# A change to a kernel

A Trainium2 kernel in raw Bass. Each change is traced through the code before it is run; then its result is given, and at the end why.

## The inputs

From the reference program:

~~~python
D_MODEL = 1024
BATCH = 1
SEQ = 512
DEPTH = 1
CHUNK = 64
D_MIX = D_MODEL
HEAD_DIM = 64
D_RWKV = D_MIX // 2
D_SB = D_MIX - D_RWKV
H_RWKV = D_RWKV // HEAD_DIM
H_SB = D_SB // HEAD_DIM
DECAY_LORA = 64
ICLR_LORA = 64
GATE_LORA = 128
VRES_LORA = 32
C_RWKV = 3 * D_RWKV + DECAY_LORA + ICLR_LORA + GATE_LORA
C_IN = C_RWKV + 3 * D_SB
SB_BLOCK = 128
N_EXPERTS = 32
TOP_K = 4
D_FF_EXPERT = D_MODEL
SWIGLU_ALPHA = 1.702
SWIGLU_LIMIT = 7.0
MOE_BLOCK = 128
NORM_EPS = 1e-6
GN_EPS = 1e-5 * HEAD_DIM
L2_EPS = 1e-12
CONV_WIDTH_A = D_MODEL // 2
CONV_K = 3
N_HEADS = 8
N_KV_GROUPS = 2
HEADS_PER_GROUP = N_HEADS // N_KV_GROUPS
ATTN_WIDTH = N_HEADS * HEAD_DIM
KV_WIDTH = N_KV_GROUPS * HEAD_DIM
CMP_BLOCK = 32
CMP_STRIDE = 16
SEL_BLOCK = 64
N_SEL = 16
WINDOW = 512
Q_BLOCK = 128
N_NSA_BRANCH = 3
ROPE_THETA = 10000.0
D_FF = 2816
N_MERGE = 2
EPS = 1e-6
NEG = -1e30
FORCE = 1e9
IN_COLS = sum(SPLIT_SIZES)
_drawn_inputs = setup_inputs
def setup_inputs(seed=0):
    out = dict(first_inputs(seed))
    for name, value in second_inputs(seed + 1).items():
        if name != "x":
            out[name + "_2"] = value
    return out
def setup_inputs(seed=0):
    import zlib
    import numpy as np
    out = dict(_drawn_inputs(seed))
    spreads = {}
    factors = {'norm1_g': 4.444,
     'decay_up': 2.854,
     'iclr_a0': 3.349,
     'k_k': 15.176,
     'lnx_w': 29.619,
     'lnx_b': 28.436,
     'q_norm_g': 6.024,
     'k_norm_g': 8.0,
     'sb_out_g': 18.217,
     'router_b': 15.018,
     'exp_b1': 8.0,
     'exp_b2': 25.41,
     'norm1_g_2': 3.165,
     'q_norm_g_2': 34.812,
     'k_norm_g_2': 34.208,
     'cmp_k_pe_2': 23.743,
     'cmp_v_pe_2': 33.072,
     'norm2_g_2': 15.36,
     'ffn_conv_b_2': 22.551,
     'norm2_g': 4.672}
    for name, (base, spread) in spreads.items():
        noise = np.random.default_rng([zlib.crc32(name.encode()), seed]).standard_normal(out[name].shape)
        drawn = base * np.exp(spread * noise) if base else spread * noise
        out[name] = jnp.asarray(drawn.astype(out[name].dtype))
    for name, factor in factors.items():
        out[name] = (out[name] * factor).astype(out[name].dtype)
    return out
~~~

## The kernel

This version passes the check below. Parts that the changes do not touch are left out, as marked.

~~~python
from contextlib import ExitStack
import numpy as np
import concourse.bass as bass
from concourse import mybir
ALU = mybir.AluOpType
ACT = mybir.ActivationFunctionType
AX = mybir.AxisListType
F32 = mybir.dt.float32
I32 = mybir.dt.int32
U32 = mybir.dt.uint32
BF16 = mybir.dt.bfloat16
P = 128
T = 512
D = 1024
KD = D // P
NT = T // P
# ... lines 17 to 25 left out
N_CMP = 31
# ... lines 27 to 39 left out
SG = 32
GROUPS = 3
CAP = GROUPS * SG
MAX_PASS = -(-T // CAP)
# ... lines 44 to 52 left out
    at, out = 0, {}
# ... lines 54 to 58 left out
CONST_AT, CONST_N = offsets(CONST_COLS)
def constants():
# ... lines 61 to 64 left out
    row, col = i[:, None], i[None, :]
# ... lines 66 to 92 left out
    at = CONST_AT["eps"]
# ... lines 94 to 101 left out
        self.at = {k: i for i, k in enumerate(keys)}
# ... lines 103 to 149 left out
    before = [[("gu", KF - 5, 3)] * 2, [("gu", KF - 3, 3)] * 2, [("fd", 0, 7), ("fd", 0, 3)], [("fd", 1, 7), ("fd", 1, 3)]]
# ... lines 151 to 173 left out
def program(nc, a, out):
# ... lines 175 to 194 left out
        two, high, main = (6, 2, 0) if g < GATE_PAIRS else (4, 0, 6)
# ... lines 196 to 216 left out
    with ExitStack() as ctx:
# ... lines 218 to 222 left out
        xT = sb("xT", [P, KD, T])
        hT = sb("hT", [P, KD, T])
# ... lines 225 to 232 left out
        psum = ctx.enter_context(nc.psum_tensor("psum", [P, 8 * T], F32))
        bank = [psum[:, i * T:(i + 1) * T] for i in range(8)]
# ... lines 235 to 237 left out
        def col(name, j=0):
            return vec[:, VEC_AT[name] + j:VEC_AT[name] + j + 1]
        def A(i, n=1):
            return arena[:, i * T:(i + n) * T]
        def R(i, n=1):
            return ring[:, i * T:(i + n) * T]
        ident = const("ident")
        ones = const("ones")
        head_ones = const("head_ones")
        eps = lambda j: cst[:, CONST_AT["eps"] + j:CONST_AT["eps"] + j + 1]
# ... lines 248 to 253 left out
        sq_ready, ss_done, rs_ready, h_ready = (sem(n) for n in ("sq_ready", "ss_done", "rs_ready", "h_ready"))
# ... lines 255 to 280 left out
        rows_ready, mix_mm, sum_ready, choice_chain, passed = (sem(n) for n in (
            "rows_ready", "mix_mm", "sum_ready", "choice_chain", "passed"))
        yr_in = [sem(f"yr_in{t}") for t in range(NT - 1)]
        yr_last = [sem(f"yr_last{r}") for r in range(TOP_K)]
        square2 = A(0, KD).rearrange("p (k t) -> p k t", k=KD)
        SS_BANK = (4, 0, 0, 4)
        moe_chain, pool_turn = sem("moe_chain"), sem("pool_turn")
        cw_in = sem("cw_in")
        x2_ready, sums_ready = sem("x2_ready"), sem("sums_ready")
        scaled_ready = sem("scaled_ready")
# ... lines 291 to 298 left out
        mg_ready, conv_ready, silu_ready, out_sent = (sem(n) for n in ("mg_ready", "conv_ready", "silu_ready", "out_sent"))
        zs = lambda m, n=1: A(m, n)
        q_sb, k_sb = A(14, 4).rearrange("p (c t) -> p c t", c=4), A(18, 4).rearrange("p (c t) -> p c t", c=4)
# ... lines 302 to 308 stand in the diff
        bonus = R(32, 4).rearrange("p (c t) -> p c t", c=4)
        gT = R(36, 4).rearrange("p (c t) -> p c t", c=4)
        aT = R(40, 4).rearrange("p (c t) -> p c t", c=4)
# ... lines 312 to 317 left out
        hflat = hT[:, :, :].rearrange("p k t -> p (k t)")
# ... lines 319 to 352 left out
        h2_d = nc.dram_tensor("h2_rows", (T, D), F32).ap()
        y_d = nc.dram_tensor("expert_rows", ((EXPERTS - 1) * CAP, D), F32).ap()
# ... lines 355 to 385 left out
        MIXED = GROUPS + NT + KD
# ... lines 387 to 463 left out
        before = {}
# ... lines 465 to 559 left out
        def _(sp):
# ... lines 561 to 564 left out
            for (kind, i), s, after in loads:
                if (kind, i) == ("ada", 2):
                    sp.dma_start(xT[:, :, :], a["xT"]).then_inc(x_in, 16)
# ... lines 568 to 616 left out
            passes = sp.value_load(n_pass[0:1, 0:1], min_val=1, max_val=MAX_PASS)
# ... lines 618 to 629 left out
            for r in range(TOP_K):
                sp.wait_ge(yr_last[r], passes * 16)
            for name, _ in chunks2:
# ... lines 633 to 645 left out
                elif name == "wa":
                    sp.dma_start(slot2(name, 4, D), w_a).then_inc(got, 16)
                elif name == "wb":
                    for g in range(2):
                        sp.dma_start(slot2(name, 4, D)[g * HD:(g + 1) * HD], w_b[g]).then_inc(got, 16)
# ... lines 651 to 653 left out
                elif name[0] == "w_o":
                    sp.dma_start(slot2(name, 4, D), w_o[:, 4 * name[1]:4 * name[1] + 4, :]).then_inc(got, 16)
# ... lines 656 to 666 left out
            for q in range(KD // 2):
                tile_evacuated(sp, ("fd", q, 4))
                tile_evacuated(sp, ("fd", q, 5))
                sp.dma_start(o[:, 2 * q + 1, :], xT[:, 2 * q + 1, :]).then_inc(out_sent, 16)
                tile_evacuated(sp, ("fd", q, 3))
                tile_evacuated(sp, ("fd", q, 2))
                sp.dma_start(o[:, 2 * q, :], xT[:, 2 * q, :]).then_inc(out_sent, 16)
            sp.wait_ge(out_sent, 16 * KD)
        @block.gpsimd
        def _(pool):
# ... lines 677 to 680 left out
            passes = pool.value_load(n_pass[0:1, 0:1], min_val=1, max_val=MAX_PASS)
# ... lines 682 to 692 left out
            def store(j, e):
                pool.wait_ge(ye_sb, j * EXPERTS + (e + 2))
                pool.sem_inc(pool_turn, 1)
                for q in range(QT4):
                    dst = y_rows[bass.ds(e, 1)][:, :, :, q * 256:(q + 1) * 256].rearrange("a s i n -> i (a s) n")
                    pool.dma_start(dst, Y[q * SG:(q + 1) * SG]).then_inc(y_out, 16)
# ... lines 699 to 701 left out
            y_rows = y_d.rearrange("(e s i) n -> e s i n", s=GROUPS, i=SG)
            with pool.Fori(0, passes) as j:
# ... lines 704 to 717 left out
                for i in range(NT * TOP_K):
                    if i == 11:
                        pool.wait_ge(mix_mm, j * MIXED + GROUPS)
# ... lines 721 to 728 left out
            pool.wait_ge(x2_ready, 1)
# ... lines 730 to 736 left out
        def _(act):
            chained = [0]
            def link(ins):
                chained[0] += 1
                ins.then_inc(act_chain, 1)
                act.wait_ge(act_chain, chained[0])
# ... lines 743 to 745 left out
                   .then_inc(evac[plan.bank(key)], 1)
            def square(k):
# ... lines 748 to 755 stand in the diff
                    act.activation(hT[:, k, :], hT[:, k, :], ACT.Identity, scale=gain[:, k:k + 1], bias=mod[:, shift + k:shift + k + 1])\
                       .then_inc(h_ready, 1)
# ... lines 758 to 766 left out
            def scaled(m):
                act.wait_ge(filled, plan.at["z", m] + 1)
                act.activation(zs(m), bank[plan.bank(("z", m))][:, :], ACT.Copy, scale=omu[:, m:m + 1]).then_inc(z_scaled, 1)
            def gates(c):
                take(("wag", c, 0), sigw[:, c, :], ACT.Sigmoid, bias=col("decay_w0", c))
                take(("wag", c, 1), aT[:, c, :], ACT.Sigmoid, bias=col("iclr_a0", c))
# ... lines 773 to 800 left out
            for c in range(4):
                if c == 2:
                    scaled(2)
                for k in range(NT):
                    act.activation(E2[:, c, k, :], E1[:, c, k, :], ACT.Exp, scale=DECAY_K, bias=nmids[:, c, k:k + 1])
                    act.activation(E1[:, c, k, :], E1[:, c, k, :], ACT.Exp, scale=-DECAY_K, bias=mids[:, c, k:k + 1]).then_inc(exp_ready, 1)
            act.activation(start_decay, mids, ACT.Exp)
            act.activation(small[:, 32:48], small[:, 0:16], ACT.Exp, scale=-1.0).then_inc(exp_ready, 1)
# ... lines 809 to 811 left out
            act.activation(kkr, bank[b][0:16, :], ACT.Sqrt).then_inc(evac[b], 1)
# ... lines 813 to 819 left out
            act.activation(qkr, bank[b][0:16, :], ACT.Sqrt, scale=eps(2)[0:16], bias=eps(3)[0:16]).then_inc(evac[b], 1)
# ... lines 821 to 849 left out
            for g in range(NT):
                act.wait_ge(inv_mm, 3 * NT + g + 1)
                act.activation(XTF[g][0:HD, :, HD:P], packed(bank[2 * g][0:HD, :]), ACT.Copy, scale=-1.0).then_inc(inv_sb, 1)
            def softplus(h):
# ... lines 854 to 862 left out
                for kt in range(NT):
                    act.activation(sb_e(h, kt), sb_e(h, kt), ACT.Ln, bias=1.0).then_inc(ln_ready, 1)
# ... lines 865 to 870 left out
            def take_y(t):
                act.wait_ge(filled, plan.at["yT", t] + 1)
                src = bank[plan.bank(("yT", t))]
                for c in range(4):
                    ins = act.activation(mixT(c)[:, t * P:(t + 1) * P], src[:, c * P:(c + 1) * P], ACT.Identity,
                                         scale=col("lnx_w", c), bias=col("lnx_b", c))
# ... lines 877 to 879 left out
            for h in range(NH):
                if h == NH - 2:
                    act.wait_ge(var_ready, NT)
                    act.activation(ystd, yvar, ACT.Sqrt, scale=1.0 / HD, bias=eps(1)).then_inc(std_ready, 1)
                    act.preload_act_table_set("natural_log_exp_and_others")
# ... lines 885 to 894 left out
            act.activation(ostd, ovar, ACT.Sqrt, scale=1.0 / HD, bias=eps(0)).then_inc(std_ready, 1)
            for t in range(NT):
                act.wait_ge(filled, plan.at["oT", t] + 1)
                src = bank[plan.bank(("oT", t))]
                for c in range(4):
                    ins = act.activation(mixT(4 + c)[:, t * P:(t + 1) * P], src[:, c * P:(c + 1) * P], ACT.Copy,
                                         scale=col("sb_out_g", c))
# ... lines 902 to 921 left out
            passes = act.value_load(n_pass[0:1, 0:1], min_val=1, max_val=MAX_PASS)
            def load_b1(e):
                rows = a["exp_b1"][0][bass.ds(e, 1), :].rearrange("o (m q x) -> o q m x", q=QT4, x=64)
                for q in range(QT4):
                    act.dma_start(B1_ROWS[q * SG:q * SG + 1].rearrange("p (m x) -> p m x", x=64), rows[:, q]).then_inc(b1_in, 16)
            def expert(j, e):
                it = j * EXPERTS + e
                act.wait_ge(glu_ready, it + 1)
                act.activation(SGM, G, ACT.Sigmoid, scale=1.702).then_inc(sig_ready, 1)
            with act.Fori(0, passes) as j:
# ... lines 932 to 940 left out
                for s in range(GROUPS):
                    act.wait_ge(mix_mm, j * MIXED + (s + 1))
                    act.activation(LAST_AT[s], bank[5 + s][:, :], ACT.Copy).then_inc(last_sb, 1)
# ... lines 944 to 951 stand in the diff
                    f, lo = {1: (0, 0), 6: (0, HALF), 7: (1, HALF), 4: (1, 0)}[n]
                    key = ("qk", g, n)
                    take(key, qk_tile(g, f)[:, lo:lo + HALF], ACT.Copy, bank[plan.bank(key)][:, 0:HALF])
            act.wait_ge(qn_sq, 1)
            act.activation(nmax[:, 0:48], nmax[:, 0:48], ACT.Sqrt, scale=1.0 / HD, bias=eps(0)).then_inc(qn_rt, 1)
# ... lines 957 to 965 left out
            def gate_step(g, n):
                key = ("mh", g, n)
                half = bank[plan.bank(key)][:, 0:HALF]
                low, high = slice(0, HALF), slice(HALF, T)
# ... lines 970 to 991 left out
            for i, (g, n) in enumerate(GATE_PRODUCTS):
                if i == 7:
                    act.wait_ge(kc_sq, 1)
                    act.activation(cstat[0:N_CMP, 0:2], cstat[0:N_CMP, 0:2], ACT.Sqrt, scale=1.0 / HD, bias=eps(0)[0:N_CMP]).then_inc(kc_rt, 1)
# ... lines 996 to 1086 left out
        def _(dve):
            chained = [0]
            def link(ins):
                chained[0] += 1
                ins.then_inc(dve_chain, 1)
                dve.wait_ge(dve_chain, chained[0])
# ... lines 1093 to 1167 left out
            def sum_gate_w(g):
# ... lines 1169 to 1172 left out
                yield
                dve.tensor_tensor(w_sum(g, 2), gate_w(g, 0, 0), gate_w(g, 0, 1), ALU.subtract).then_inc(sums_ready, 1)
                yield
                dve.wait_ge(sums_ready, QK_SUMS + 4 + 4 * g + 1)
                dve.tensor_tensor(w_sum(g, 1), w_sum(g, 0), gate_w(g, 0, 0), ALU.subtract).then_inc(sums_ready, 1)
                yield
                dve.wait_ge(sums_ready, QK_SUMS + 4 + 4 * g + 3)
                dve.tensor_tensor(w_sum(g, 3), gate_w(g, 1, 0), w_sum(g, 1), ALU.subtract).then_inc(sums_ready, 1)
                yield
# ... lines 1182 to 1197 left out
            def add_out(g, n):
# ... lines 1199 to 1204 left out
                x = xT[:, 2 * g + f, t * HALF:(t + 1) * HALF]
# ... lines 1206 to 1213 left out
            def add_step(g, n):
# ... lines 1215 to 1218 left out
                elif n == 3:
                    add_gate(g, 3)
# ... lines 1221 to 1235 stand in the diff
            dve.wait_ge(tables_act, 1)
            dve.tensor_tensor(cond, sigc, vec[:, VEC_AT["c"]:VEC_AT["c"] + KD], ALU.mult).then_inc(tables_dve, 1)
# ... lines 1238 to 1270 left out
            ada(0)
            ada(1)
# ... lines 1273 to 1284 stand in the diff
                dve.scalar_tensor_tensor(out=zs(m)[:, 1:T], in0=bank[b][:, 0:T - 1], scalar=col("shift_mu", m),
                                         in1=zs(m)[:, 1:T], op0=ALU.mult, op1=ALU.add).then_inc(evac[b], 1)
            def key_scale(c):
                tile_evacuated(dve, ("z", 4 + c))
                dve.tensor_scalar(kkT[:, c, :], zs(4 + c), col("k_k", c), None, ALU.mult).then_inc(kk0_ready, 1)
            def key_rate(c):
                tile_evacuated(dve, ("wag", c, 1))
                t = bonus[:, c, :]
                link(dve.tensor_scalar(t, aT[:, c, :], col("k_a", c), omka[:, c:c + 1], ALU.mult, ALU.add))
# ... lines 1294 to 1318 left out
            for c in range(4):
                tile_evacuated(dve, ("wag", c, 0))
                for k in range(NT):
                    ins = dve.tensor_tensor_scan(E1[:, c, k, :], ones, sigw[:, c, k * P:(k + 1) * P], 0.0, ALU.mult, ALU.add)
# ... lines 1323 to 1332 left out
            for c in range(4):
                tile_evacuated(dve, ("z", c))
                dve.scalar_tensor_tensor(out=bonus[:, c, :], in0=zs(c), scalar=col("r_k", c), in1=zs(4 + c),
# ... lines 1336 to 1338 left out
            dve.reciprocal(kkr, kkr).then_inc(inverse_ready, 1)
# ... lines 1340 to 1349 left out
            dve.reciprocal(qkr, qkr).then_inc(inverse_ready, 1)
# ... lines 1351 to 1478 left out
            for h in range(NH):
                for piece, step in pieces_of(h):
# ... lines 1481 to 1487 left out
                    elif h == NH - 2 and piece == "low":
                        dve.wait_ge(std_ready, 1)
                        link(dve.reciprocal(ystd, ystd))
                        for k in range(NT):
                            y = by_head(y_at(k))
                            rs = ystd[:, k * NH:(k + 1) * NH].rearrange("p (c j) -> p c j", j=2)
                            dve.tensor_tensor(y, y, rs[:, :, :, None].to_broadcast([P, 4, 2, HD]), ALU.mult).then_inc(yn_ready, 1)
# ... lines 1495 to 1502 left out
            link(dve.reciprocal(ostd, ostd))
            for t in range(NT):
                o = o_tok[:, t, :].rearrange("p (h d) -> p h d", h=NH)
                dve.tensor_tensor(o, o, ostd[:, t * NH:(t + 1) * NH, None].to_broadcast([P, NH, HD]), ALU.mult).then_inc(on_ready, 1)
            for m in range(KD):
                b = plan.bank(("wo", m))
                dve.wait_ge(filled, plan.at["wo", m] + 1)
                dve.scalar_tensor_tensor(out=xT[:, m, :], in0=bank[b][:, :], scalar=mod[:, 16 + m:17 + m], in1=xT[:, m, :],
# ... lines 1511 to 1519 stand in the diff
            link_evac(dve.tensor_tensor(LG, bank[plan.bank(("lgT",))][:, 0:P].rearrange("p (t e) -> p t e", t=NT),
                                        row("router_b")[:, None, :].to_broadcast([P, NT, EXPERTS]), ALU.add), ("lgT",))
# ... lines 1522 to 1524 left out
            dve.tensor_tensor(TOPG, TOPV[:, :, 0:TOP_K], TOPV[:, :, 0:1].to_broadcast([P, NT, TOP_K]), ALU.subtract).then_inc(top_ready, 1)
# ... lines 1526 to 1529 left out
            every = const("expert")[:, None, :].to_broadcast([P, NT, EXPERTS])
            for r in range(TOP_K):
                ins = dve.tensor_tensor(PICK[r], every, TOPF[:, :, r:r + 1].to_broadcast([P, NT, EXPERTS]), ALU.is_equal)
# ... lines 1533 to 1539 left out
            link(dve.reciprocal(GSUM, GSUM))
            link(dve.tensor_tensor(TOPG, TOPG, GSUM[:, :, None].to_broadcast([P, NT, TOP_K]), ALU.mult))
            for r in range(TOP_K):
                ins = dve.tensor_tensor(PICK[r], PICK[r], TOPG[:, :, r:r + 1].to_broadcast([P, NT, EXPERTS]), ALU.mult)
# ... lines 1544 to 1567 left out
            passes = dve.value_load(n_pass[0:1, 0:1], min_val=1, max_val=MAX_PASS)
# ... lines 1569 to 1572 left out
            def spread_bias():
                dve.stream_shuffle(B1_ALL, B1_ROWS, [0] * SG).then_inc(moe_chain, 1)
            def mark_slots(j, n):
                dve.wait_ge(idx_mm, j * LOOKS + n + 1)
                for t in range(NT):
                    dve.tensor_scalar(OH[:, t, :].rearrange("p (q s) -> p q s", q=QT4), const("iota", SG)[:, None, :].to_broadcast([P, QT4, SG]), SLOT_IN[:, t, bass.ds(n, 1)], None, ALU.is_equal)
                    ins = dve.scalar_tensor_tensor(out=OH_ID[:, t, :, :], in0=const("iota", GROUPS)[:, :, None].to_broadcast([P, GROUPS, 2]),
                                                   scalar=SLOT_GROUP[:, t, bass.ds(n, 1)], op0=ALU.is_equal, op1=ALU.mult,
                                                   in1=token[:, t, None, :].to_broadcast([P, GROUPS, 2]))
                ins.then_inc(oh_ready, 1)
            def split_slots(j):
                dve.tensor_scalar(SLOT_GROUP, POS, float(SG), None, ALU.is_ge).then_inc(choice_chain, 1)
                dve.wait_ge(choice_chain, j * CHOICE_LINKS + 1)
                dve.scalar_tensor_tensor(out=SLOT_GROUP, in0=POS, scalar=2.0 * SG, in1=SLOT_GROUP, op0=ALU.is_ge, op1=ALU.add).then_inc(choice_chain, 1)
                dve.wait_ge(choice_chain, j * CHOICE_LINKS + 2)
                dve.scalar_tensor_tensor(out=SLOT_IN, in0=SLOT_GROUP, scalar=-float(SG), in1=POS, op0=ALU.mult, op1=ALU.add).then_inc(choice_chain, 1)
# ... lines 1589 to 1617 left out
            def turn_activations(j, e):
# ... lines 1619 to 1621 left out
                dve.transpose(aT2.rearrange("p (m c i) -> p m c i", c=2, i=SG), GT).then_inc(aT_sb, 1)
# ... lines 1623 to 1628 left out
            with dve.Fori(0, passes) as j:
# ... lines 1630 to 1671 left out
                for t in range(NT):
                    ins = dve.scalar_tensor_tensor(out=LAST_GATE[:, t, :], in0=const("iota", GROUPS), scalar=SLOT_GROUP[:, t, EXPERTS - 1:EXPERTS],
                                                   in1=GATE[:, t, EXPERTS - 1:EXPERTS].to_broadcast([P, GROUPS]), op0=ALU.is_equal, op1=ALU.mult)
                ins.then_inc(choice_chain, 1)
                dve.wait_ge(choice_chain, j * CHOICE_LINKS + 10)
                for s in range(GROUPS):
                    for t in range(NT):
                        ins = dve.tensor_scalar(LAST_SRC[s][:, t, :].rearrange("p (q i) -> p q i", q=QT4),
                                                const("iota", SG)[:, None, :].to_broadcast([P, QT4, SG]),
# ... lines 1681 to 1697 left out
                for m in range(KD):
                    dve.wait_ge(mix_mm, j * MIXED + (GROUPS + NT + m))
                    dve.scalar_tensor_tensor(out=xT[:, m, :], in0=bank[m][:, :], scalar=mod[:, 40 + m:41 + m], in1=xT[:, m, :],
# ... lines 1701 to 1703 left out
                dve.wait_ge(passed, j + 1)
            dve.sem_inc(x2_ready, 1)
            def sum_qk_w(c):
# ... lines 1707 to 1717 stand in the diff
                dve.wait_ge(sums_ready, 4 + 4 * u + 1)
                dve.tensor_tensor(w_sum(u, 1), w_sum(u, 0), qk_h(u, 0, 0), ALU.subtract).then_inc(sums_ready, 1)
                dve.wait_ge(sums_ready, 4 + 4 * u + 3)
# ... lines 1721 to 1726 left out
                x = qk_tile(g, f)[:, lo:lo + HALF]
                dve.tensor_tensor(x, x, bank[plan.bank(key)][:, 0:HALF], ALU.add).then_inc(evac[plan.bank(key)], 1)
# ... lines 1729 to 1740 stand in the diff
                if i == 14:
                    for t in range(NT):
# ... lines 1743 to 1753 left out
            link(dve.reciprocal(nmax[:, 0:48], nmax[:, 0:48]))
            link(dve.tensor_scalar(stats[:, :, 0:8], stats[:, :, 0:8], HD ** -0.5, None, ALU.mult))
            def rotate(n, x1, x2, o1, o2, t):
# ... lines 1757 to 1759 left out
                if len(shape) == 4:
                    cs = [c[:, None, None, :].to_broadcast(shape) for c in (cos, sin)]
                else:
                    cs = [c[:, None, :].to_broadcast(shape) for c in (cos, sin)]
# ... lines 1764 to 1775 left out
            def add_positions(j, name, key):
                b = plan.bank(key)
                dve.wait_ge(filled, plan.at[key] + 1)
                for half in range(2):
                    at = VEC_AT[name] + half * CMP_STRIDE
                    ins = dve.tensor_tensor(kv_pe[j][half].rearrange("p (n i) -> p n i", i=CMP_STRIDE),
                                            bank[b][:, :].rearrange("p (n i) -> p n i", i=CMP_STRIDE),
                                            vec[:, None, at:at + CMP_STRIDE].to_broadcast([P, T // CMP_STRIDE, CMP_STRIDE]), ALU.add)
                ins.then_inc(evac[b], 1)
            for t in range(NT):
# ... lines 1786 to 1789 left out
                link(dve.tensor_tensor(q, q, stats[:, t, 0:8, None].to_broadcast([P, 8, HD]), ALU.mult))
                link(dve.tensor_tensor(q, q, row("q_norm_g_2")[:, None, :].to_broadcast([P, 8, HD]), ALU.mult))
# ... lines 1792 to 1795 left out
                link(dve.tensor_tensor(k, k, stats[:, t, 8:12].rearrange("p (b g) -> p b g", b=2)[:, :, :, None].to_broadcast([P, 2, 2, HD]), ALU.mult))
                g = row("k_norm_g_2")[:, HD:3 * HD].rearrange("p (b d) -> p b d", b=2)[:, :, None, :].to_broadcast([P, 2, 2, HD])
# ... lines 1798 to 1801 left out
                if t in (1, 2):
                    for _ in sum_gate_w(t - 1):
                        pass
# ... lines 1805 to 1823 left out
            def masked_scores(t):
                sc = hk(crow[t % 2])
                bias = const("cmp_bias")[:, t * 32:t * 32 + N_CMP]
# ... lines 1827 to 1834 left out
                dve.tensor_tensor(sc, sc, cmx[:, :, None].to_broadcast([P, NH, N_CMP]), ALU.subtract).then_inc(cs_ready, 1)
            def gated_weights(t):
# ... lines 1837 to 1843 left out
                dve.tensor_tensor(sc, sc, ok[:, None, :].to_broadcast([P, NH, N_CMP]), ALU.mult).then_inc(cp_ready, 1)
# ... lines 1845 to 1887 left out
            def spread_work():
                product(3)
                yield
                yield from convolve(0)
                for c in range(4):
# ... lines 1893 to 1895 left out
                    yield
                    if c < 3:
                        yield from convolve(c + 1)
                first, second = sum_gate_w(GATE_PAIRS), sum_gate_w(GATE_PAIRS + 1)
                for what in (first, first, 0, first, 1, first, 2, second, 3, 4, second, 5, second, 6, second):
                    if what in range(KD):
                        branch(what)
                    else:
                        next(what)
                    yield
            spread = spread_work()
# ... lines 1907 to 1919 left out
            for p in range(1, PAIRS):
# ... lines 1921 to 1924 left out
                for _ in range(spread_steps(p)):
                    next(spread)
# ... lines 1927 to 1949 left out
            for g, n in GATE_PRODUCTS:
                add_out(g, n)
                if n == 3:
                    if g + 2 < KD // 2:
                        sum_out_w(g + 2)
# ... lines 1955 to 1960 stand in the diff
            gate_low(1)
            up_high(0)
            for m in range(KF):
# ... lines 1964 to 1968 left out
                conv(A(24 + m % 2), A(22 + m % 2), [col("ffn_conv_w_2", KF * j + m) for j in range(3)], col("ffn_conv_b_2", m), conv_ready)
# ... lines 1970 to 2006 left out
            def add_down(q, n):
# ... lines 2008 to 2013 left out
                x = xT[:, 2 * q + f, t * HALF:(t + 1) * HALF]
# ... lines 2015 to 2041 left out
        def _(pe):
            mm = pe.matmul
            def turn(key, parts, rows=P):
                b = plan.bank(key)
                pe.wait_ge(evac[b], plan.turn(key))
                for c, x in enumerate(parts):
                    ins = pe.transpose(bank[b][0:rows, c * P:(c + 1) * P], x, ident)
                ins.then_inc(filled, 1)
            def fill(key, parts, cols=T, tiles_from=None):
# ... lines 2051 to 2053 left out
                dst = bank[b][:, 0:cols]
                for i, (l, r) in enumerate(parts):
                    if tiles_from is not None:
# ... lines 2057 to 2067 stand in the diff
                    ins = mm(bank[5][:, 4 * n + j:4 * n + j + 1], acc[n % 2][:, j * P:(j + 1) * P], ones[:, 0:1], start=True, stop=True)
                ins.then_inc(mod_mm, 1)
            pe.wait_ge(x_in, 32)
            sum_mod(0)
            sum_mod(1)
            for k in range(KD):
# ... lines 2074 to 2079 stand in the diff
            def win(name, width=512):
                at = slot_of["win", name] * MAX_CHUNK
                return ring[:, at:at + KD * width].rearrange("p (k n) -> p k n", k=KD)
            def z_tile(name, j):
# ... lines 2084 to 2086 left out
                fill(("z", WIN[name][1][j]), [(w[:, k, j * P:(j + 1) * P], hT[:, k, :]) for k in range(KD)],
                     tiles_from=0 if (name, j) == ("lora", 0) else None)
            def v_tile(t):
# ... lines 2090 to 2092 left out
                fill(("v", t), [(hT[:, k, t * P:(t + 1) * P], win("sv")[:, k, :]) for k in range(KD)])
            def gates(c):
                cs = slice(c * P, (c + 1) * P)
# ... lines 2096 to 2116 left out
            def turn_tokens(k, j):
                ks = slice(k * P, (k + 1) * P)
# ... lines 2119 to 2297 left out
            def logits(h, new, again):
# ... lines 2299 to 2308 left out
                for kt in (0, 1, 3, 2):
                    if new:
                        ins = mm(sb_logits(kt), k_sb[hp, c, kt * P:(kt + 1) * P], q_sb[hp, c, kt * P:T], start=(kt != 3), stop=True,
                                 skip_group_check=True)
                        if kt == 2:
                            ins.then_inc(l_mm, 1)
                    if again:
                        mm(sb_sums(kt), k_sb[gp, d, kt * P:(kt + 1) * P], q_sb[gp, d, kt * P:T], start=(kt != 3), stop=True,
                           skip_group_check=True)
            def sums(h, kts):
                pe.wait_ge(sp_ready, h * NT + NT)
                for kt in kts:
                    dst = sb_sums(kt)
                    ins = mm(dst, const("neg_tri"), sb_e(h, kt), start=False, stop=True, skip_group_check=True)
                    for k2 in range(kt + 1, NT):
                        ins = mm(dst[:, (k2 - kt) * P:], const("neg_ones"), sb_e(h, k2), start=False, stop=True, skip_group_check=True)
                    ins.then_inc(r_mm, 1)
            def values(h):
                hs = slice(h * HD, (h + 1) * HD)
# ... lines 2328 to 2331 left out
                for t in range(NT):
                    for kt in range(t + 1):
                        ins = mm(sb_out[:, t * HD:(t + 1) * HD], sb_w(kt)[:, (t - kt) * P:(t - kt + 1) * P], v_sb[:, kt, hs],
                                 start=(kt == 0), stop=(kt == t), skip_group_check=True)
# ... lines 2336 to 2383 left out
            for m in range(KD):
                mixed_out(m, upper)
                if m >= 2:
# ... lines 2387 to 2392 stand in the diff
            for k in range(KD):
                pe.wait_ge(h_ready, KD + k + 1)
                for t in range(NT):
                    ins = mm(bank[b][t * EXPERTS:(t + 1) * EXPERTS, 0:P], router_w[:, k, :], hT[:, k, t * P:(t + 1) * P],
# ... lines 2397 to 2400 left out
            for t in range(NT):
                ts = slice(t * P, (t + 1) * P)
                for i in range(2):
                    turn(("ht", t, i), [hT[:, 4 * i + c, ts] for c in range(4)])
            pe.wait_ge(route_ready, 1)
            for t in range(NT):
                fill(("pos", t), [(ones, SEL[:, i, :]) for i in range(t)] + [(const("strict"), SEL[:, t, :])], cols=EXPERTS)
            fill(("cnt",), [(ones, SEL[:, t, :]) for t in range(NT)], cols=EXPERTS)
# ... lines 2409 to 2411 left out
            for t in range(NT):
                for q in range(QT4):
                    ins = mm(bank[b][q * EXPERTS:(q + 1) * EXPERTS, t * P:(t + 1) * P], GATE[:, t, :], ident, start=True, stop=True)
# ... lines 2415 to 2421 left out
            passes = pe.value_load(n_pass[0:1, 0:1], min_val=1, max_val=MAX_PASS)
# ... lines 2423 to 2428 left out
            def hidden(j, e, freed, first=0):
# ... lines 2430 to 2432 left out
                for k in range(KD):
                    pe.wait_ge(w1_in[k], it * 16 + 16)
                    w = w1_slot(k).rearrange("p (m q x) -> p q m x", q=QT4, x=64)
                    for s in range(GROUPS):
                        for q in range(QT4):
                            ins = mm(bank[first + s][q * SG:(q + 1) * SG, :], XG[:, k, s * SG:(s + 1) * SG], w[:, q],
# ... lines 2439 to 2441 left out
            def rows(j, e):
# ... lines 2443 to 2445 left out
                for k in range(KD):
                    if k % 2 == 0:
                        pe.wait_ge(w2_in[k // 2], it * 16 + 16)
                    for s in range(GROUPS):
                        for q in range(QT4):
                            ins = mm(bank[3 + s // 2][q * SG:(q + 1) * SG, (s % 2) * 256:(s % 2 + 1) * 256], aT2k[:, s, k // 2, k % 2, :],
                                     w2_slot(k)[:, q * 256:(q + 1) * 256], start=(k == 0 and s != 1), stop=(k == KD - 1),
                                     skip_group_check=True)
                            if s == GROUPS - 1:
                                ins.then_inc(w2_free, 1)
            with pe.Fori(0, passes) as j:
# ... lines 2457 to 2473 left out
                for s in range(GROUPS):
                    for t in range(NT):
                        ins = pe.transpose(bank[5 + s][:, t * P:(t + 1) * P], LAST_SRC[s][:, t, :], ident)
                    ins.then_inc(mix_mm, 1)
                pe.wait_ge(ye_sb, j * EXPERTS + (EXPERTS + 1))
                pe.wait_ge(last_sb, j * GROUPS + GROUPS)
                for half in range(2):
                    for q in range(QT4):
                        qp = slice(q * SG, (q + 1) * SG)
                        mm(bank[2 * q + half][:, :], B2[qp, half * P:(half + 1) * P], GATE_T[qp, :], start=True, stop=True, skip_group_check=True)
                for s in range(GROUPS):
                    for half in range(2):
                        for q in range(QT4):
                            qp = slice(q * SG, (q + 1) * SG)
                            ins = mm(bank[2 * q + half][:, :], Y[qp, s, half * P:(half + 1) * P], LAST_AT[s][qp, :], start=False, stop=True,
                                     skip_group_check=True)
                ins.then_inc(y_free, 1)
                for t in range(NT):
                    pe.wait_ge(sum_ready, j * NT + (t + 1))
                    total = YR[t * TOP_K]
                    for m in range(KD):
                        ins = mm(bank[m][:, t * P:(t + 1) * P], total[:, m * P:(m + 1) * P], ident, start=False, stop=True,
                                 skip_group_check=True)
                        if m == KD - 1 or t == NT - 1:
# ... lines 2498 to 2506 stand in the diff
                pe.wait_ge(evac[b], plan.turn(key))
                left, right, h_sums, w_sums = {
                    1: (qk_h(g, 0, 0), qk_w(g, 0, 0), 0, 0), 2: (qk_h(g, 1, 0), qk_w(g, 1, 0), 0, 0),
# ... lines 2510 to 2519 left out
                for k in range(4):
                    if (g, n) == (0, 1):
                        pe.wait_ge(h_ready, 2 * KD + k + 1)
                    ins = mm(bank[b][:, 0:HALF], left[:, k, :], right[:, k, :], start=(k == 0 and n in (1, 2, 5)), stop=(k == 3),
                             skip_group_check=True)
# ... lines 2525 to 2529 left out
            fill(("kc",), [(w[:, k, 0:P], hT[:, k, :]) for k in range(KD)])
            fill(("vc",), [(w[:, k, P:2 * P], hT[:, k, :]) for k in range(KD)])
            for t in range(NT):
                fill(("g2", t), [(hT[:, k, t * P:(t + 1) * P], w[:, k, 256:280]) for k in range(KD)], cols=24)
            def project(key):
# ... lines 2535 to 2538 left out
                fill(key, [(w[:, k, c * P:(c + 1) * P], hT[:, k, :]) for k in range(KD)])
            def gate_product(g, n):
# ... lines 2541 to 2551 left out
                for k in range(4):
                    ins = mm(bank[b][:, 0:HALF], left[:, k, :], right[:, k, :], start=(k == 0 and n in (1, 2, 5)), stop=(k == 3),
                             skip_group_check=True)
# ... lines 2555 to 2560 left out
            for i in range(CMP_BLOCK):
                for g in range(2):
                    gp = slice(g * HD, (g + 1) * HD)
# ... lines 2564 to 2584 left out
            pe.transpose(bank[b][:, 0:N_CMP], kcn, ident[0:N_CMP, 0:N_CMP]).then_inc(filled, 1)
# ... lines 2586 to 2704 left out
            for p in range(PAIRS):
# ... lines 2706 to 2708 left out
                for _ in range(loop_steps(p)):
                    next(beside)
                weigh(p)
            for what, m, n in last_gates():
# ... lines 2713 to 2719 left out
                wb = slot2("wb", 4, D)
                fill(("mg", m, 3), [(wb[:, k, m * P:(m + 1) * P], ybT[:, k, :]) for k in range(4)])
            def out_product(g, n):
# ... lines 2723 to 2739 left out
                for k in range(4):
                    ins = mm(bank[b][:, 0:HALF], left[:, k, :], right[:, k, :], start=(k == 0 and n in (1, 2, 5)), stop=(k == 3),
                             skip_group_check=True)
                ins.then_inc(filled, 1)
            for i, (g, n) in enumerate(GATE_PRODUCTS):
                if i in (15, 20, 26):
                    for k in range(2):
                        sum_square(3, 2 * (15, 20, 26).index(i) + k)
# ... lines 2748 to 2753 stand in the diff
                pe.wait_ge(evac[b], plan.turn(key))
                left, right, summed = {
                    1: (w_part(m, 0, 0), h_part(0, 0), 0), 2: (w_part(m, 1, 0), h_part(1, 0), 0),
# ... lines 2757 to 2768 left out
                for k in range(4):
                    ins = mm(bank[b][:, 0:HALF], left[:, k, :], right[:, k, :], start=(k == 0 and n in (1, 2, 5)), stop=(k == 3),
                             skip_group_check=True)
# ... lines 2772 to 2774 left out
            def down_product(q, n):
# ... lines 2776 to 2791 left out
                for k in range(HK):
# ... lines 2793 to 2796 left out
                    ins = mm(bank[b][:, 0:HALF], left, right, start=(k == 0 and n in (1, 2, 5)), stop=(k == HK - 1), skip_group_check=True)
# ... lines 2798 to 2800 left out
def kernel(**inputs):
# ... lines 2802 to 2818 left out
    arrays = dict(vecs=vecs, consts=constants(),
                  xT=np.ascontiguousarray(i["x"][0].T.reshape(KD, P, T).transpose(1, 0, 2)))
# ... lines 2821 to 2832 left out
~~~

## The check

Each version is built for the chip and then run in the instruction-level simulator with its race detector on. The run must end, and the outputs must be finite and agree with the reference within bounds. A version can fail by a data race, a semaphore race, a deadlock, NaN or inf, wrong values, a read of memory that it has not written, or a refusal by the build. The simulator fills memory that was never written with NaN and refuses most reads of bytes that still belong to an earlier tile.

## Change 1, to the kernel above

~~~diff
--- before.py
+++ after.py
@@ -302,7 +302,10 @@
         v_sb = A(22, 4).rearrange("p (t n) -> p t n", t=4)
         up_wa, up_g = A(26), A(27)
         acc = [A(28), A(29)]
-        rstd = A(30)
+        root_q = A(30)[:, 0:P]
+        SPREAD_BANK = 4
+        SS_AT = (1, 3, None, 6)
+        SPREAD_AT = (2, 4, 5, 7)
         KR = R(16, 8).rearrange("p (c j t) -> p c j t", c=4, j=2)
         ktT = R(24, 4).rearrange("p (c t) -> p c t", c=4)
         btT = R(28, 4).rearrange("p (c t) -> p c t", c=4)
@@ -748,8 +751,8 @@
                 act.activation(hT[:, k, :], xT[:, k, :], ACT.Square).then_inc(sq_ready, 1)
             def root(stage):
                 if stage != 2:
-                    act.wait_ge(ss_done, (1, 2, None, 3)[stage])
-                act.activation(rstd, bank[SS_BANK[stage]][:, :], ACT.Sqrt, scale=1.0 / D, bias=eps(0)).then_inc(rs_ready, 1)
+                    act.wait_ge(ss_done, SS_AT[stage])
+                act.activation(root_q, bank[SS_BANK[stage]][:, 0:P], ACT.Sqrt, scale=1.0 / D, bias=eps(0)).then_inc(rs_ready, 1)
             def scale_shift(stage, shift):
                 for k in range(KD):
                     act.wait_ge(scaled_ready, stage * (KD + 1) + k + 2)
@@ -944,8 +947,8 @@
                 for k in range(KD):
                     act.wait_ge(x2_tile, j * KD + (k + 1))
                     act.activation(square2[:, k, :], xT[:, k, :], ACT.Square).then_inc(sq2_ready, 1)
-                act.wait_ge(mix_mm, j * MIXED + MIXED)
-            act.wait_ge(x2_ready, 1)
+            act.preload_act_table_set("sqrt_and_others")
+            act.wait_ge(mix_mm, passes * MIXED)
             root(2)
             for g, n in GATE_PRODUCTS:
                 if n in (1, 4, 6, 7):
@@ -1221,15 +1224,18 @@
                     if g % GATE_PAIRS + 2 < GATE_PAIRS:
                         for _ in sum_gate_w(g + 2):
                             pass
+            def invert_root(stage):
+                dve.wait_ge(rs_ready, 2 * stage + 1)
+                dve.reciprocal(root_q, root_q).then_inc(rs_ready, 1)
             def norm_plain(stage, name):
-                dve.wait_ge(rs_ready, stage + 1)
-                link(dve.reciprocal(rstd, rstd))
+                dve.wait_ge(ss_done, SPREAD_AT[stage])
                 for k in range(KD):
-                    dve.scalar_tensor_tensor(out=hT[:, k, :], in0=xT[:, k, :], scalar=col(name, k), in1=rstd,
+                    dve.scalar_tensor_tensor(out=hT[:, k, :], in0=xT[:, k, :], scalar=col(name, k), in1=bank[SPREAD_BANK][:, :],
                                              op0=ALU.mult, op1=ALU.mult).then_inc(h_ready, 1)
-            def scale_tiles():
+            def scale_tiles(stage):
+                dve.wait_ge(ss_done, SPREAD_AT[stage])
                 for k in range(KD):
-                    dve.tensor_tensor(hT[:, k, :], xT[:, k, :], rstd, ALU.mult).then_inc(scaled_ready, 1)
+                    dve.tensor_tensor(hT[:, k, :], xT[:, k, :], bank[SPREAD_BANK][:, :], ALU.mult).then_inc(scaled_ready, 1)
             dve.wait_ge(tables_in, 32)
             dve.tensor_scalar(omka, vec[:, VEC_AT["k_a"]:VEC_AT["k_a"] + 4], -1.0, 1.0, ALU.mult, ALU.add)
             dve.tensor_scalar(omu, vec[:, VEC_AT["shift_mu"]:VEC_AT["shift_mu"] + NZ], -1.0, 1.0, ALU.mult, ALU.add)
@@ -1273,12 +1279,11 @@
             angles()
             ada(2)
             ada(3)
-            dve.wait_ge(rs_ready, 1)
-            link(dve.reciprocal(rstd, rstd))
+            invert_root(0)
             modulation(0, 16, 4)
             dve.scalar_tensor_tensor(out=gain[:, :], in0=mod[:, 8:16], scalar=1.0, in1=vec[:, VEC_AT["norm1_g"]:VEC_AT["norm1_g"] + KD],
                                      op0=ALU.add, op1=ALU.mult).then_inc(scaled_ready, 1)
-            scale_tiles()
+            scale_tiles(0)
             def shift(m):
                 b = plan.bank(("z", m))
                 dve.wait_ge(z_scaled, SHIFTED.index(m) + 1)
@@ -1511,9 +1516,8 @@
                                          op0=ALU.mult, op1=ALU.add).then_inc(evac[b], 1)
             dve.scalar_tensor_tensor(out=gain[:, :], in0=mod[:, 32:40], scalar=1.0, in1=vec[:, VEC_AT["norm2_g"]:VEC_AT["norm2_g"] + KD],
                                      op0=ALU.add, op1=ALU.mult).then_inc(scaled_ready, 1)
-            dve.wait_ge(rs_ready, 2)
-            link(dve.reciprocal(rstd, rstd))
-            scale_tiles()
+            invert_root(1)
+            scale_tiles(1)
             dve.wait_ge(filled, plan.at["lg",] + 1)
             dve.tensor_copy(logits_T, bank[plan.bank(("lg",))][:, 0:P]).then_inc(evac[plan.bank(("lg",))], 1)
             dve.wait_ge(filled, plan.at["lgT",] + 1)
@@ -1707,11 +1711,14 @@
                 g = 2 * c
                 loaded2(dve, ("q2", "kv2")[c])
                 dve.tensor_tensor(qk_sum(g, 0), qk_w(g, 0, 1), qk_w(g, 0, 0), ALU.subtract).then_inc(sums_ready, 1)
+                yield
                 dve.tensor_tensor(qk_sum(g, 2), qk_w(g, 1, 1), qk_w(g, 0, 1), ALU.subtract).then_inc(sums_ready, 1)
+                yield
                 dve.wait_ge(sums_ready, 12 * c + 1)
                 dve.tensor_tensor(qk_sum(g, 1), qk_w(g, 1, 1), qk_sum(g, 0), ALU.subtract).then_inc(sums_ready, 1)
                 dve.wait_ge(sums_ready, 12 * c + 3)
                 dve.tensor_tensor(qk_sum(g, 3), qk_w(g, 1, 0), qk_sum(g, 1), ALU.subtract).then_inc(sums_ready, 1)
+                yield
             def sum_qk_h(u):
                 dve.tensor_tensor(w_sum(u, 0), qk_h(u, 0, 1), qk_h(u, 1, 1), ALU.add).then_inc(sums_ready, 1)
                 dve.tensor_tensor(w_sum(u, 2), qk_h(u, 0, 0), qk_h(u, 0, 1), ALU.subtract).then_inc(sums_ready, 1)
@@ -1729,12 +1736,18 @@
             def tile_formed(c, t):
                 for n in ((2, 3), (4, 5))[t % 2]:
                     tile_evacuated(dve, ("qk", 2 * c + t // 2, n))
-            sum_qk_w(0)
+            q_sums = sum_qk_w(0)
+            next(q_sums)
+            invert_root(2)
+            next(q_sums)
             norm_plain(2, "norm1_g_2")
+            for _ in q_sums:
+                pass
             dve.wait_ge(h_ready, 3 * KD)
             sum_qk_h(0)
             sum_qk_h(1)
-            sum_qk_w(1)
+            for _ in sum_qk_w(1):
+                pass
             for i, (g, n) in enumerate(GATE_PRODUCTS):
                 if n in (2, 3, 7):
                     add_qk(g, 5 if n == 7 else n)
@@ -1955,6 +1968,7 @@
                     else:
                         dve.wait_ge(filled, plan.at["w_o", g, 3] + 1)
                         sum_w(g - 2)
+            invert_root(3)
             norm_plain(3, "norm2_g_2")
             sum_h()
             gate_low(0)
@@ -2057,11 +2071,23 @@
                         pe.wait_ge(h_ready, tiles_from + i + 1)
                     ins = mm(dst, l, r, start=(i == 0), stop=(i == len(parts) - 1))
                 ins.then_inc(filled, 1)
+            def sum_quarters(stage, k, squares):
+                for q in range(NT):
+                    ins = mm(bank[SS_BANK[stage]][q * SG:(q + 1) * SG, 0:P], ones[:, 0:SG], squares[:, k, q * P:(q + 1) * P],
+                             start=(k == 0), stop=(k == KD - 1), skip_group_check=True)
+                return ins
             def sum_square(stage, k):
                 pe.wait_ge(sq_ready, (0, 1, None, 2)[stage] * KD + k + 1)
-                ins = mm(bank[SS_BANK[stage]][:, :], ones, hT[:, k, :], start=(k == 0), stop=(k == KD - 1))
+                ins = sum_quarters(stage, k, hT)
                 if k == KD - 1:
                     ins.then_inc(ss_done, 1)
+            def spread(stage):
+                pe.wait_ge(rs_ready, 2 * stage + 2)
+                for q in range(NT):
+                    qp = slice(q * SG, (q + 1) * SG)
+                    ins = mm(bank[SPREAD_BANK][:, q * P:(q + 1) * P], ident[qp, q * SG:q * SG + 1].to_broadcast([SG, P]), root_q[qp, :],
+                             start=True, stop=True, skip_group_check=True)
+                ins.then_inc(ss_done, 1)
             def sum_mod(n):
                 pe.wait_ge(ada_used, n + 1)
                 for j in range(4):
@@ -2074,6 +2100,7 @@
                 sum_square(0, k)
             sum_mod(2)
             sum_mod(3)
+            spread(0)
             def loaded(name):
                 s = slot_of["win", name]
                 pe.wait_ge(slot_in[s], 16 * load_of["win", name])
@@ -2387,6 +2414,7 @@
                     sum_square(1, m - 2)
             for k in range(KD - 2, KD):
                 sum_square(1, k)
+            spread(1)
             pe.wait_ge(moe_in, 16)
             b = plan.bank(("lg",))
             pe.wait_ge(evac[b], plan.turn(("lg",)))
@@ -2498,9 +2526,10 @@
                             ins.then_inc(mix_mm, 1)
                 for k in range(KD):
                     pe.wait_ge(sq2_ready, j * KD + (k + 1))
-                    ins = mm(bank[SS_BANK[2]][:, :], ones, square2[:, k, :], start=(k == 0), stop=(k == KD - 1))
+                    ins = sum_quarters(2, k, square2)
                 ins.then_inc(mix_mm, 1)
             pe.wait_ge(x2_ready, 1)
+            spread(2)
             def qk_product(g, n):
                 key = ("qk", g, n)
                 b = plan.bank(key)
@@ -2748,6 +2777,7 @@
                 out_product(g, n)
             for k in range(KD - 2, KD):
                 sum_square(3, k)
+            spread(3)
             def half_product(m, n):
                 key = ("gu", m, n)
                 b = plan.bank(key)
~~~

### Trace

1. Hunks in order.
- `rstd` becomes `root_q = A(30)[:, 0:P]`. `SPREAD_BANK = 4`, `SS_AT` and `SPREAD_AT` are new.
- `root` waits on `SS_AT` and reads columns 0:128 of the sum bank.
- ACT pass loop: the per-pass wait on `mix_mm` and the later wait on `x2_ready` go. A table preload and one wait for `passes * MIXED` come.
- DVE: `invert_root` is new. `norm_plain` and `scale_tiles` read bank 4.
- Stages 0 and 1 call `invert_root` and `scale_tiles(stage)`.
- `sum_qk_w` becomes a generator, interleaved with stage 2.
- Stage 3 gains `invert_root(3)`.
- PE: `sum_quarters` and `spread` are new, with four calls of `spread`.

2. Values of `ss_done`. Stage 0 sum gives 1 and `spread(0)` gives 2. Stage 1 gives 3 and 4. Stage 2 has no increment for its sum, since `mix_mm` carries it, and its spread gives 5. Stage 3 gives 6 and 7. `SS_AT = (1, 3, None, 6)` and `SPREAD_AT = (2, 4, 5, 7)` match. Every increment is made by PE in program order.

3. Values of `rs_ready`. ACT brings it to 1, DVE waits `2 * stage + 1` = 1 and brings it to 2, and PE waits 2. Stage 1 runs 3, 4; stage 2 runs 5, 6; stage 3 runs 7, 8. Can ACT's increment 3 arrive before DVE's 2? `root(1)` needs `ss_done` 3, and PE issues that after `spread(0)`, which waited for 2. `root(2)` waits for the final `mix_mm`, after `spread(1)`. `root(3)` needs 6, after `spread(2)`. No increment can take another's place.

4. Deadlock in stage 0? PE runs `sum_mod(2)`, `sum_mod(3)`, `spread(0)`. DVE runs `ada(2)`, `ada(3)`, `invert_root(0)`, `modulation`, `gain`, `scale_tiles(0)`. The sum_mod products need `ada_used` up to 4, which precedes the inversion, and `modulation` needs products ahead of the spread. No cycle appears.

5. `sum_quarters`. For q = 0 the output is partitions 0:32, columns 0:128, from `ones[:, 0:SG]` and tokens 0:128. For q = 3 it is partitions 96:128 and tokens 384:512. Does `start=(k == 0)` in q = 1 clear q = 0? The Trainium skill's PSUM page makes the cleared region bank by written quadrants, so each quadrant has its own bits. With k = 0 starting and k = 1..7 adding, each quadrant gets its full sum. All 128 contraction rows are used, so these are column tiles in disjoint quadrants, and the same page allows those in one bank.

6. `root_q` is written on all 128 partitions and 128 columns by ACT, then inverted by DVE after its wait, so it is written before PE reads it. The earlier `link` on the reciprocal is replaced by `rs_ready`, which PE awaits. The DVE tile multiply reads one SBUF tensor and one PSUM tensor, a legal pair.

7. Removed ACT wait in the pass loop. Could `square2` of pass 1 overwrite squares that PE still reads in pass 0? Before those writes ACT waits `j * MIXED + (s + 1)`, that is MIXED + 1 for j = 1, and PE reaches that count only after the pass 0 sums. After the loop `passes * MIXED` covers the last sums in bank 0. The `x2_ready` wait protected the write to A(30) too; PE's `sum_ready` waits, which follow DVE's sums over the `YR` tiles, precede its last `mix_mm` increments. PE and DVE keep their `x2_ready` order. Printed lines show no other user of A(30) here.

8. `sum_qk_w(0)`: sum 0 gives 1, then the inversion, sum 2 gives 2, then the norm, then sum 1 waits 1 and gives 3, and sum 3 waits 3 and gives 4. `sum_qk_h` waits such as `4 + 4 * u + 1` keep their base, since the generator is drained first. `sum_qk_w(1)` is drained by its loop.

9. `spread`, by value. For q = 0 the stationary is `ident[0:32, 0:1]` broadcast to [32, 128]: row 0 is ones, the others zeros. The product puts `root_q[0, :]` on all 128 partitions, columns 0:128 of bank 4. For q = 3 it takes `ident[96:128, 96:97]` and partition 96 into columns 384:512. Repeated `start=True` clears bits but not data, and the columns are disjoint with no accumulation. The values are right.

10. `spread`, by placement in the array. The contraction has 32 rows, starting at partitions 0, 32, 64 and 96, so the four matmuls sit in four different row tiles. All write `bank[SPREAD_BANK][:, q * P:(q + 1) * P]`: bank 4, all four quadrants. Does anything separate q = 0 from q = 1? The loop has no wait between its products; the only increment is on the last, `ins.then_inc(ss_done, 1)`. The TensorE page of the Trainium skill says matmuls in distinct row groups run concurrently, starting about 4 ns apart. Completion in order does not make the bank accesses disjoint in time. The PSUM page says different row tiles may not access one bank at the same time, that software must synchronise them, and that two such writes into one bank and quadrant raise a collision at 4 or more fp32 columns. Here each has 128 columns. Disjoint columns do not help, since the collision is by bank and quadrant.

11. Comparison with printed partial-row products: `mm(bank[2 * q + half][:, :], B2[qp, ...], GATE_T[qp, :])` uses a separate bank for each q, so adjacent row tiles never meet. The new spread lacks that separation.

12. Other uses of bank 4. DVE now reads it for tiles k = 1..7 while PE may begin a product at the first `h_ready`: the lora tile, `lg` or qk (0, 1). Those banks come from the plan, whose lines are left out, so no finding rests there. The sums at stages 1 and 2 stay in bank 0. On the wo outputs, stage 1's spread follows squares of all eight xT tiles, hence their evacuation.

13. Weighing. Counts, values, starts and removed waits close. The open fault is the unordered quartet of row tiles in bank 4, met first in `spread(0)` and on every schedule. The forecast is a PSUM bank conflict, with doubt over whether the check models row-tile concurrency and over the hidden bank plan.

Verdict before the run: it fails with a data race (chance of passing: 45 in 100).

### Result

The version failed with a data race.

~~~text
PsumBankConflict: PSUM bank conflict (core 0): PE WRITE(psum) and the earlier PE WRITE(psum) both use PSUM bank 4, partitions 0-31, and nothing orders them: the earlier instruction is PE instruction #49 and engine PE is only synchronized with PE instructions through #40. PSUM collision: two Tensor Engine matmuls from different row tiles (stationary operands at SBUF partitions 0 and 32, tiling mode 32x128) write the same PSUM bank quadrant (partitions 0-127 and 0-127) without ordering. The PE array runs different row tiles of one tiling mode concurrently; on trn2 this is NRT error 1004 (PSUM_COLLISION) at 4 or more fp32 columns per matmul and silently wrong sums at 1-2 columns.
Prior Instruction I-5734 :  PE Matmult wait:S[rs_ready]>=2 out=[dt.float32@psum_set+2048:[[4096, 128], [1, 128]]] in=[dt.float32@arena_set+15360:[[16384, 32], [1, 128]], dt.float32@cst_set:[[2317, 32], [0, 128]]] start_tensor_calc=True stop_tensor_calc=True tile_size=(32, 128) tile_position=(0, 0) 
Current Instruction I-5735 :  PE Matmult out=[dt.float32@psum_set+2176:[[4096, 128], [1, 128]]] in=[dt.float32@arena_set+539648:[[16384, 32], [1, 128]], dt.float32@cst_set+74176:[[2317, 32], [0, 128]]] start_tensor_calc=True stop_tensor_calc=True tile_size=(32, 128) tile_position=(32, 0) 
~~~

## Trying a fix

Step 10 found it: I-5734 and I-5735 are `spread(0)`'s q = 0 and q = 1 products, at tile_position (0, 0) and (32, 0), both in bank 4. All four need one row tile; contracting over all 128 partitions supplies that with unchanged values.

~~~diff
--- before.py
+++ after.py
@@ -2085,6 +2085,5 @@
                 pe.wait_ge(rs_ready, 2 * stage + 2)
                 for q in range(NT):
-                    qp = slice(q * SG, (q + 1) * SG)
-                    ins = mm(bank[SPREAD_BANK][:, q * P:(q + 1) * P], ident[qp, q * SG:q * SG + 1].to_broadcast([SG, P]), root_q[qp, :],
+                    ins = mm(bank[SPREAD_BANK][:, q * P:(q + 1) * P], ident[:, q * SG:q * SG + 1].to_broadcast([P, P]), root_q,
                              start=True, stop=True, skip_group_check=True)
                 ins.then_inc(ss_done, 1)
~~~

Column `q * SG` of `ident` is one only in row `q * SG`, so the full contraction still selects that row. Every row of `root_q` is written and finite, so the zero terms add nothing. With one full tile, queue order separates the four writes, and all counts stay. The remaining risk is a hidden bank plan that reuses bank 4 while DVE still reads the spread, or a hidden user of A(30). Passing is more likely than not. Chance of passing: 77 in 100.

The patched version passed the check.

The run confirms that the four full-row products raise no conflict and that the left-out bank plan and users of A(30) brought no second fault; the patched version was not run on a chip. The patch cures the fault with queue order alone and adds no wait. It gives up the 32-row contraction and any concurrency of the four products, while the quarter sums and the 128-column root stay. One row tile was a choice and not a need: a wait for each product to complete before the next one would also have ordered the four writes. The printed code shows no other place to mend.

## Why change 1 failed

The rule is in the Trainium skill's PSUM page: two TensorE writes from different row tiles may not use one bank and quadrant at once, and software must provide the order. Before the change, `ones` against the full `hT[:, k, :]` or `square2[:, k, :]` kept each sum on one row tile, where queue order was enough.

A chip would be harmed: the page reports error 1004 at 4 or more fp32 columns, and each matmul of the failing `spread` has 128. This kernel on a chip: not run.

The trace in hindsight. The forecast was right. Step 10 decided it, and step 13 placed the fault first in `spread(0)`, as the run showed. The recounts agree: `ss_done` runs 1 to 7, `rs_ready` 1 to 8, and `mix_mm` rises 3 + 11 + 1 = 15 per pass, equal to MIXED. Step 11's contrast holds, since `bank[2 * q + half]` keeps each row tile in its own banks. The result settles step 13's doubt whether the check models row tiles. Steps 7 and 12 lean partly on left-out lines, namely the users of A(30) and the bank plan; the patched version keeps those accesses and the check raised nothing there.

To carry over. When a change splits a product into matmuls that contract over slices of the 128 partitions, check that those from different row tiles do not write one PSUM bank and quadrant with nothing that orders them; disjoint columns are no protection.
